# A change to a kernel

A Trainium2 kernel in raw Bass for eight cores. Each change is traced through the code before it is run; then its result is given, and at the end why.

## The inputs

From the reference program:

~~~python
D_MODEL = 1024
BATCH = 8
SEQ = 4096
DEPTH = 1
MIX_WIDTH = D_MODEL
HG_HEADS = 4
HG_DK = 128
HG_DV = 128
HG_KEY_WIDTH = HG_HEADS * HG_DK
HG_VAL_WIDTH = HG_HEADS * HG_DV
HG_CHUNK = 64
ATT_HEADS = 8
ATT_KV_HEADS = 2
ATT_GROUP = ATT_HEADS // ATT_KV_HEADS
ATT_HD = 64
ATT_Q_WIDTH = ATT_HEADS * ATT_HD
ATT_KV_WIDTH = ATT_KV_HEADS * ATT_HD
WINDOW = 128
ATT_BLOCK = 128
HG_COLS = 2 * HG_KEY_WIDTH + 2 * HG_VAL_WIDTH
ATT_COLS = ATT_Q_WIDTH + 2 * ATT_KV_WIDTH
IN_COLS = HG_COLS + ATT_COLS
D_FF = 2816
CONV_W = 3
EPS = 1e-6
def setup_inputs(seed: int = 0) -> dict:
    key = jax.random.key(seed)
    ks = jax.random.split(key, 16)
    f32 = jnp.float32
    nrm = lambda k, shape, s: jax.random.normal(k, shape, f32) * s
    return {
        "x": jax.random.normal(ks[0], (BATCH, SEQ, D_MODEL), f32),
        "norm_mix_w": 1.0 + nrm(ks[1], (DEPTH, D_MODEL), 0.02),
        "w_in": nrm(ks[2], (DEPTH, D_MODEL, IN_COLS), D_MODEL ** -0.5),
        "b_attn": nrm(ks[3], (DEPTH, ATT_COLS), 0.02),
        "lb_logits": nrm(ks[4], (DEPTH + 1, HG_KEY_WIDTH), 0.1),
        "hg_norm_w": 1.0 + nrm(ks[5], (DEPTH, HG_DV), 0.02),
        "sinks": nrm(ks[6], (DEPTH, ATT_HEADS), 0.5),
        "w_out": nrm(ks[7], (DEPTH, MIX_WIDTH, D_MODEL), MIX_WIDTH ** -0.5),
        "norm_ffn_w": 1.0 + nrm(ks[8], (DEPTH, D_MODEL), 0.02),
        "w_gate": nrm(ks[9], (DEPTH, D_MODEL, D_FF), D_MODEL ** -0.5),
        "w_up": nrm(ks[10], (DEPTH, D_MODEL, D_FF), D_MODEL ** -0.5),
        "conv_w": nrm(ks[11], (DEPTH, CONV_W, D_FF), CONV_W ** -0.5),
        "conv_b": nrm(ks[12], (DEPTH, D_FF), 0.02),
        "w_down": nrm(ks[13], (DEPTH, D_FF, D_MODEL), D_FF ** -0.5),
        "final_norm_w": 1.0 + nrm(ks[14], (D_MODEL,), 0.02),
    }
~~~

## The kernel

This version passes the check below. Parts that the changes do not touch are left out, as marked.

~~~python
import os
from contextlib import ExitStack
import numpy as np
import concourse.bass as bass
import concourse.mybir as mybir
from concourse.bass_utils import run_bass_kernel_spmd
F32 = mybir.dt.float32
BF16 = mybir.dt.bfloat16
ALU = mybir.AluOpType
AF = mybir.ActivationFunctionType
P = 128
D = 1024
KC = 8
T = 512
NSUB = 4
SEQ = 4096
DFF = 2816
NFC = 22
INC = 2816
EPS = 1e-6
NW = 11
WSLOT = 2048
C_LBL = 0
C_HGW = 8
C_SINK = 9
C_BQ = 17
C_BK = 21
C_CW = 22
C_CB = 88
C_BV = 110
NCST = 238
def _tiles(specs):
    out, o = [], 0
    for (a, b) in specs:
        out.append((o, a, b))
        o += a * b
    return out
W_IN_FM = [512, 1024, 1536, 0]
W_IN_HI = 2048
W_IN_AKAV = 2560
W_IN_TILES = _tiles([(KC, 256)] * 8 + [(4, 512)] * 2 + [(KC, 256)])
W_OUT_TILES = _tiles([(4, 512)] * 4)
W_GU_TILES = _tiles([(KC, 256)] * 11)
W_DOWN_SPECS = [(nh, fg, 4 if fg < 5 else 2) for nh in range(2) for fg in range(6)]
W_DOWN_TILES = _tiles([(a, 512) for (_, _, a) in W_DOWN_SPECS])
DOWN_TILES = [(4, 0), (4, 4), (4, 8), (4, 12), (4, 16), (2, 20)]
NT = SEQ // T
SC_Q = 128 ** -0.5
N_DOWN = len(W_DOWN_TILES)
N_OUT = len(W_OUT_TILES)
N_GU = 2 * len(W_GU_TILES)
IN_CH = ["g0", "g1", "g2", "g3", "f0", "ak", "f1", "aq0", "f2", "aq1", "f3", "av", "aq2", "aq3",
         "q0", "q1", "q2", "q3", "hi0", "hi1", "hi2", "hi3"]
IN_W = [2, 3, 0, 10, 4, 1, 5, 6, 7, 8, 9]
IN_SEQ = IN_CH[:16] + ["T0", "T1"] + IN_CH[16:]
IN_BANKS = [(0, 2, 3, 6, 7)[i % 5] for i in range(14)] + [0, 3, 1, 2, 0, 3, 0, 3, 0, 3]
N_IN = len(IN_CH)
def in_bank(name):
    return IN_BANKS[IN_SEQ.index(name)]
def last_in_bank(bank, end=len(IN_SEQ)):
    had = [IN_SEQ[i] for i in range(end) if IN_BANKS[i] == bank]
    return had[-1] if had else None
def in_tile(name):
    kind, i = name.rstrip("0123"), int(name[-1]) if name[-1].isdigit() else 0
    return {"f": 0, "g": 2, "aq": 4, "q": 6}[kind] + i // 2 if kind in ("f", "g", "aq", "q") else {"hi": 8, "ak": 10, "av": 10}[kind]
def w_base(t):
    return 0 if t == 0 else len(IN_W) + N_OUT + N_GU + (t - 1) * (len(IN_W) + N_DOWN + N_OUT + N_GU)
def w_in_at(t, tile):
    return w_base(t) + IN_W.index(tile)
def w_down_at(t, nh, ti):
    if t + 1 == NT:
        return w_base(NT) + nh * 6 + ti
    return w_base(t + 1) + len(IN_W) + nh * (6 + N_OUT) + ti
def w_out_at(t, i):
    return w_base(t) + len(IN_W) + (6 if t > 0 else 0) + i
def w_gu_at(t, g, up):
    return w_base(t) + len(IN_W) + (N_DOWN if t > 0 else 0) + N_OUT + 2 * g + up
def n_s(t, s):
    return 4 * t + s + 1
def n_in(t, name):
    return N_IN * t + IN_CH.index(name) + 1
def n_c(t, c):
    return NFC * t + c + 1
def n_kv(t, s, ci):
    return 8 * t + 2 * s + ci + 1
def n_u(t, s, kvh):
    return 8 * t + 2 * s + kvh + 1
def n_down(t, nh, pair, ti, si):
    return 48 * t + ((nh * 2 + pair) * 6 + ti) * 2 + si + 1
def n_dend(t, nh, pair, si):
    return n_down(t, nh, pair, 5, si) if (t, nh) != (NT - 1, 1) else n_down(t, nh, pair, 2 + 3 * si, 1)
def n_dadd(t, nh, pair, si):
    return 8 * t + (nh * 2 + pair) * 2 + si + 1
def blocks_of(t, s):
    return [(1, 1)] if t == 0 and s == 0 else [(0, s), (1, 1 + s)]
def input_stage(t):
    def ch(*names):
        for n in names:
            yield ("T", t, int(n[1])) if n[0] == "T" else ("in", t, n)
    yield from ch("g0", "g1", "g2", "g3", "f0", "ak", "f1", "aq0")
    yield ("fx", t, 0)
    yield from ch("f2", "aq1")
    yield ("fx", t, 1)
    yield from ch("f3", "av", "aq2")
    yield ("fx", t, 2)
    yield from ch("aq3")
    yield ("fx", t, 3)
    yield from ch("q0")
    yield ("sc", t, 0)
    yield from ch("q1", "T0", "T1")
    yield ("am", t, 0)
    yield from ch("q2")
    for s in range(3):
        yield ("pv", t, s, 0)
        yield ("pv", t, s, 1)
        yield ("sc", t, s + 1)
        yield from ch(("q3", "hi1", "hi3")[s])
        yield ("am", t, s + 1)
        yield ("aT", t, s)
        if s < 2:
            yield from ch(("hi0", "hi2")[s])
def down_groups(t):
    for nh in range(2):
        for pair in range(2):
            if (t, nh) == (NT - 1, 1):
                order = [(ti, si) for si in range(2) for ti in range(6)]
            else:
                order = [(ti, si) for ti in range(6) for si in range(2)]
            for ti, si in order:
                r = [("dn", t, nh, pair, ti, si)]
                if ti == 5:
                    r.append(("da", t, nh, pair, si))
                yield r
def mixer_stage(t):
    groups = down_groups(t - 1) if t > 0 else iter(())
    def dn(n):
        for _ in range(n):
            yield from next(groups, [])
    def at(kind, *which):
        yield (kind, t) + which
    yield from dn(2)
    yield from at("pv", 3, 0)
    yield from at("pv", 3, 1)
    yield from dn(2)
    yield from at("kv", 0, 0)
    yield from at("S", 0)
    yield from dn(1)
    yield from at("aT", 3)
    yield from at("keep")
    yield from dn(2)
    yield from at("o", 0)
    yield from dn(1)
    yield from at("one", 0)
    yield from at("kv", 0, 1)
    yield from dn(2)
    yield from at("mx", 0)
    yield from dn(2)
    for s in range(1, NSUB):
        yield from at("kv", s, 0)
        yield from at("S", s)
        yield from at("op", s - 1)
        yield from at("o", s)
        yield from dn(1)
        yield from at("one", s)
        yield from at("kv", s, 1)
        yield from at("n2q", s - 1)
        yield from dn(2)
        yield from at("mx", s)
        if s < NSUB - 1:
            yield from dn(4)
            yield from at("n2s", s - 1)
            yield from dn(2)
            yield from at("n2b", s - 1)
            yield from dn(3)
    yield from dn(2)
    yield from at("n2s", 2)
    yield from at("op", 3)
    yield from at("n2q", 3)
    yield from at("n2b", 2)
    yield from dn(5)
    yield from at("n2s", 3)
    yield from at("n2b", 3)
    yield from dn(2)
def ffn_stage(t):
    side = {}
    def put(rnd, *piece):
        side.setdefault(rnd, []).append(piece)
    for s in range(NSUB):
        if t > 0:
            put(2 * s, "fq", t - 1, s)
            put(2 * s + 1, "fs", t - 1, s)
            put(2 * s + 2, "st", t - 1, s)
        if t + 1 < NT:
            put(2 * s + 5, "x", t + 1, s)
            put(3 * s + 8, "n1q", t + 1, s)
            put(3 * s + 9, "n1s", t + 1, s)
            put(3 * s + 11, "n1b", t + 1, s)
    for i in range(NFC + 2):
        if i < NFC:
            yield ("gu", t, i)
            yield ("cva", t, i)
        if 0 <= i - 1 < NFC:
            yield ("cvb", t, i - 1)
        if 0 <= i - 2 < NFC:
            yield ("cvd", t, i - 2)
        yield from side.get(i, [])
def plan():
    for s in range(NSUB + 2):
        if s < NSUB:
            yield ("n1q", 0, s)
        if 1 <= s <= NSUB:
            yield ("n1s", 0, s - 1)
            yield ("n1b", 0, s - 1)
    yield ("masks", 0)
    for t in range(NT):
        yield from input_stage(t)
        yield from mixer_stage(t)
        yield from ffn_stage(t)
    for r in down_groups(NT - 1):
        yield from r
        if r[-1][0] == "da" and r[-1][2] == 1:
            s = 2 * r[-1][3] + r[-1][4]
            yield ("fq", NT - 1, s)
            yield ("fs", NT - 1, s)
            yield ("st", NT - 1, s)
def build_nc():
    nc = bass.Bass("TRN2", target_bir_lowering=False)
    x_d = nc.dram_tensor("x", [SEQ, D], F32, kind="ExternalInput").ap()
    win_d = nc.dram_tensor("w_in", [P, KC * INC], F32, kind="ExternalInput").ap()
    wout_d = nc.dram_tensor("w_out", [P, KC * D], F32, kind="ExternalInput").ap()
    wg_d = nc.dram_tensor("w_gate", [P, KC * DFF], F32, kind="ExternalInput").ap()
    wu_d = nc.dram_tensor("w_up", [P, KC * DFF], F32, kind="ExternalInput").ap()
    wd_d = nc.dram_tensor("w_down", [P, NFC * D], F32, kind="ExternalInput").ap()
    nw_d = nc.dram_tensor("nw3", [P, 3, D], F32, kind="ExternalInput").ap()
    cst_d = nc.dram_tensor("cst", [P, NCST], F32, kind="ExternalInput").ap()
    out_d = nc.dram_tensor("out", [SEQ, D], F32, kind="ExternalOutput").ap()
    scr_cols = KC * INC + KC * D + 2 * KC * DFF + NFC * D
    scr_d = nc.dram_tensor("wscr", [P, scr_cols], BF16, kind="Internal").ap()
    stream = []
    copy_at, copies = {}, 0
    def stream_add(mat, src, tiles, ti):
        nonlocal copies
        o, a, b = tiles[ti]
        first = (mat, ti) not in copy_at
        if first:
            copy_at[mat, ti] = copies
            copies += a * b
        stream.append((src[:, o:o + a * b], a, b, copy_at[mat, ti], first))
    for t in range(NT + 1):
        if t < NT:
            for i in IN_W:
                stream_add("in", win_d, W_IN_TILES, i)
        if t > 0:
            for i in range(6):
                stream_add("down", wd_d, W_DOWN_TILES, i)
        if t < NT:
            for i in range(N_OUT):
                stream_add("out", wout_d, W_OUT_TILES, i)
        if t > 0:
            for i in range(6, 12):
                stream_add("down", wd_d, W_DOWN_TILES, i)
        if t < NT:
            for g in range(len(W_GU_TILES)):
                stream_add("gate", wg_d, W_GU_TILES, g)
                stream_add("up", wu_d, W_GU_TILES, g)
    wb_with, wb_count, copied_by = [], [0] * NW, {}
    for j, (_, _, _, at, first) in enumerate(stream):
        if first:
            wb_count[j % NW] += 1
            copied_by[at] = j
        wb_with.append(wb_count[j % NW])
    with ExitStack() as es:
        def sb(name, shape, dt):
            return es.enter_context(nc.sbuf_tensor(name, shape, dt))
        def sem(name):
            return es.enter_context(nc.semaphore(name))
        xt = [sb(f"xt{i}", [P, NSUB, D], F32) for i in range(2)]
        ubf = [sb(f"ubf{i}", [P, D], BF16) for i in range(2)]
        uT = sb("uT", [P, KC, T], BF16)
        wsl = [sb(f"wsl{i}", [P, WSLOT], BF16) for i in range(NW)]
        nw3 = sb("nw3s", [P, 3, D], F32)
        cst = sb("csts", [P, NCST], F32)
        stat = sb("stat", [P, 64], F32)
        cns = sb("cns", [P, 40], F32)
# ... lines 285 to 302 left out
        t1 = sb("t1", [P, 512], F32)
# ... lines 304 to 306 left out
        PT = [sb(f"PT{i}", [P, 2, 512], BF16) for i in range(2)]
# ... lines 308 to 313 left out
        ps_all = es.enter_context(nc.psum_tensor("ps", [P, 8, 512], F32))
# ... lines 315 to 320 left out
        def psb(i):
            return ps[i].bitcast(BF16).rearrange("p (c t) -> p c t", t=P)
        def heads(ap):
            return ap.rearrange("p (h t) -> p h t", t=P)
        lb, oml = cns[:, 0:4], cns[:, 4:8]
        esink, bq8, tmp4 = cns[:, 12:20], cns[:, 20:24], cns[:, 24:28]
        lnoml, nhalf = cns[:, 28:32], cns[:, 32:33]
# ... lines 328 to 332 left out
        d_cst, d_nw, d_nw2 = sem("d_cst"), sem("d_nw"), sem("d_nw2")
# ... lines 334 to 336 left out
        d_w = [sem(f"d_w{i}") for i in range(NW)]
        d_wc = [sem(f"d_wc{i}") for i in range(NW)]
        d_wb = [sem(f"d_wb{i}") for i in range(NW)]
# ... lines 340 to 344 left out
        a_c0, a_cst = sem("a_c0"), sem("a_cst")
# ... lines 346 to 351 left out
        v_c0, v_cst, v_mask = sem("v_c0"), sem("v_cst"), sem("v_mask")
# ... lines 353 to 355 left out
        v_sT, v_st, v_S, v_t1, v_mx = sem("v_sT"), sem("v_st"), sem("v_S"), sem("v_t1"), sem("v_mx")
# ... lines 357 to 374 left out
        def read_out(t, name):
            kind, i = name.rstrip("0123"), int(name[-1]) if name[-1].isdigit() else 3
            if kind == "ak":
                return a_ak, t + 1
            if kind == "T":
                return a_ktok, 2 * t + i + 1
            return {"f": a_fA, "av": v_va, "aq": a_aq, "q": v_q, "g": a_gs, "hi": a_vt}[kind], n_s(t, i)
        def bank_free(t, name):
            i = IN_SEQ.index(name)
            prev = last_in_bank(IN_BANKS[i], i)
            if prev:
                return read_out(t, prev)
            if i == 0 or i > 4 or t == 0:
                return None
            return [None, (a_sl, n_c(t - 1, 20)), (v_act, n_c(t - 1, 20)), (a_sl, n_c(t - 1, 21)), (v_act, n_c(t - 1, 21))][i]
        def score_bank(kvh):
            return (4, 6)[kvh]
        def pv_bank(kvh):
            return (2, 1)[kvh]
        def gu_banks(c):
            return ((6, 7), (4, 5), (2, 3))[c % 3]
        def casts_until(step):
            kind, t = step[0], step[1]
            if kind == "n1q" and t == 0:
                return (2, 3, 5, 7)[step[2]]
            if kind == "in":
                return w_in_at(t, in_tile(step[2])) + NW
            if kind == "dn" and t == 0 and step[2] == 0 and step[3] == 1 and step[5] == 0:
                return w_down_at(t, 1, step[4]) + 1
            if kind == "op" and t == 0:
                return w_out_at(t, 0) + NW
            if kind == "gu" and step[2] % 2 == 0:
                return w_gu_at(t, step[2] // 2, 0) + NW
            return 0
        def wtile(j):
            _, a, b, _, _ = stream[j]
            return wsl[j % NW][:, 0:a * b].rearrange("p (a b) -> p a b", b=b)
        def landing(j):
            if stream[j][4]:
                return d_wc[j % NW], 16 * wb_with[j]
            return d_w[j % NW], 16 * (j // NW + 1 - wb_with[j])
        def cols(s):
            return slice(s * P, (s + 1) * P)
        block = es.enter_context(nc.Block())
        @block.tensor
        def _(e):
            landed = set()
            def weights(j):
                if j not in landed:
                    landed.add(j)
                    e.wait_ge(*landing(j))
                return wtile(j)
            def norm_T(src, bank, done):
                pv = psb(bank)
                for c in range(KC):
                    i = e.transpose(out=pv[:, c, :], in_=src[:, c * P:(c + 1) * P], identity=ident[:])
                i.then_inc(done, 1)
            for step in plan():
# ... lines 433 to 581 left out
                elif kind == "op":
                    s = step[2]
                    e.wait_ge(v_mx, n_s(t, s))
                    e.wait_ge(a_mxb, n_s(t, s))
                    for nh in range(2):
# ... lines 587 to 603 left out
                elif kind == "gu":
# ... lines 605 to 615 left out
                    else:
                        e.wait_ge(v_c2, n_c(t, c - 3))
                    for up, bank in ((0, bg), (1, bu)):
                        if c >= 3 and up:
                            e.wait_ge(v_act, n_c(t, c - 3))
                        w = weights(w_gu_at(t, c // 2, up))
                        for kc in range(KC):
                            m = e.matmul(ps[bank], lhsT=w[:, kc, cols(c % 2)], rhs=vT[:, kc, :], start=(kc == 0), stop=(kc == KC - 1))
                        m.then_inc(p_u if up else p_g, 1)
        @block.scalar
        def _(e):
            def square(xin, ub, n, done):
                e.activation(out=ub[:], in_=xin, func=AF.Square, accum_out=stat[:, n:n + 1]).then_inc(done, 1)
            e.wait_ge(v_c0, 1)
            e.activation(out=tmp4, in_=tmp4, func=AF.Exp).then_inc(a_c0, 1)
            e.wait_ge(v_cst, 1)
            e.activation(out=lnoml, in_=oml, func=AF.Ln)
            e.activation(out=esink, in_=cst[:, C_SINK:C_SINK + 8], func=AF.Exp).then_inc(a_cst, 1)
            for step in plan():
                kind, t = step[0], step[1]
                xb = t % 2
                if kind == "n1q":
                    s = step[2]
                    if t == 0:
                        e.wait_ge(d_x0[s], 16)
                    else:
                        e.wait_ge(d_x[xb][s], 16 * ((t + 1) // 2))
                    if s >= 2:
                        e.wait_ge(p_n1, n_s(t, s - 2))
                    elif t > 0:
                        e.wait_ge(p_n2, n_s(t - 1, s + 2))
                    square(xt[xb][:, s, :], ubf[s % 2], 4 * s, a_q1)
                elif kind == "n1b":
                    s = step[2]
                    e.wait_ge(p_n1, n_s(t, s))
                    e.activation(out=uT[:, :, cols(s)], in_=psb(s % 2), func=AF.Copy).then_inc(a_n1, 1)
                elif kind == "in":
                    name = step[2]
# ... lines 654 to 656 left out
                    if ch == "f":
                        e.wait_ge(p_in, n_in(t, name))
                        e.activation(out=fA[h], in_=src, func=AF.Exp, scale=-1.0).then_inc(a_fA, 1)
                        e.wait_ge(a_fA, n_s(t, h))
                        e.activation(out=fB[h], in_=fA[h], func=AF.Ln, bias=1.0).then_inc(a_fB, 1)
                        e.activation(out=eb[:, h, :], in_=fA[h], func=AF.Ln, scale=lb[:, h:h + 1], bias=1.0).then_inc(a_fC, 1)
                    elif ch == "g":
                        e.wait_ge(p_in, n_in(t, name))
                        e.activation(out=gsil[:, h, :], in_=src, func=AF.Silu).then_inc(a_gs, 1)
                    elif ch == "aq":
                        e.wait_ge(p_in, n_in(t, name))
                        e.activation(out=aqT[:, h, :], in_=src, func=AF.Identity, scale=0.125, bias=bq8[:, h:h + 1]).then_inc(a_aq, 1)
                    elif ch == "hi":
                        e.wait_ge(p_in, n_in(t, name))
                        e.activation(out=vtok[:, h, :], in_=src, func=AF.Copy).then_inc(a_vt, 1)
                    elif ch == "ak":
                        e.wait_ge(p_in, n_in(t, name))
                        e.activation(out=akT[:, P:5 * P], in_=src, func=AF.Identity, bias=bk).then_inc(a_ak, 1)
                elif kind == "fx":
                    h = step[2]
                    e.wait_ge(v_fB, n_s(t, h))
                    e.activation(out=fB[h], in_=fB[h], func=AF.Exp, scale=-1.0, bias=lnoml[:, h:h + 1]).then_inc(a_fX, 1)
                    e.activation(out=eb[:, h, :], in_=eb[:, h, :], func=AF.Exp).then_inc(a_eb, 1)
                elif kind == "T":
                    i = step[2]
                    e.wait_ge(p_T, 2 * t + i + 1)
                    e.activation(out=ktok[:, 2 * i:2 * i + 2, :].rearrange("p s (h t) -> p (s h) t", t=P), in_=psb(in_bank(f"T{i}")), func=AF.Copy).then_inc(a_ktok, 1)
                elif kind == "sc":
                    s = step[2]
                    for kvh in range(2):
                        b0 = score_bank(kvh)
                        e.wait_ge(p_as, n_u(t, s, kvh))
                        if t == 0 and s == 0:
                            e.activation(out=PT[kvh][:, 1], in_=ps[b0 + 1], func=AF.Exp).then_inc(a_P, 1)
                        else:
                            e.activation(out=PT[kvh][:], in_=ps_all[:, b0:b0 + 2, :], func=AF.Exp).then_inc(a_P, 1)
                elif kind == "aT":
                    s = step[2]
                    e.wait_ge(p_aT, n_s(t, s))
                    e.activation(out=mixA[:, :, cols(s)], in_=psb(1)[:, 0:4, :], func=AF.Copy).then_inc(a_mxb, 1)
                elif kind == "keep":
                    e.wait_ge(p_as, n_u(t, 3, 1))
                    e.activation(out=akT[:, 0:P], in_=akT[:, 4 * P:5 * P], func=AF.Copy).then_inc(a_akc, 1)
                elif kind == "kv":
                    n = n_kv(t, *step[2:])
                    e.wait_ge(v_S, n)
                    e.activation(out=Sbf[n % 3][:], in_=Sst[:], func=AF.Copy).then_inc(a_Sbf, 1)
                elif kind == "o":
                    s = step[2]
                    e.wait_ge(p_o, n_s(t, s))
                    e.activation(out=sq[:], in_=ps[7], func=AF.Square).then_inc(a_osq, 1)
                elif kind == "one":
                    s = step[2]
                    e.wait_ge(p_one, n_s(t, s))
                    e.activation(out=rs[:], in_=ps[6], func=AF.Ln, scale=1.0 / P, bias=EPS).then_inc(a_rl, 1)
                    e.wait_ge(a_rl, n_s(t, s))
                    e.activation(out=rs[:], in_=rs[:], func=AF.Exp, scale=-0.5).then_inc(a_rs, 1)
                elif kind == "fq":
                    s = step[2]
# ... lines 716 to 718 left out
                    else:
                        e.wait_ge(p_n2, n_s(min(t + 1, NT - 1), s + 2))
                    square(xt[xb][:, s, :], ubf[s % 2], 32 + 4 * s, a_qf)
                elif kind == "n2q":
# ... lines 723 to 727 left out
                elif kind == "n2b":
                    s = step[2]
                    e.wait_ge(p_n2, n_s(t, s))
                    e.activation(out=vT[:, :, cols(s)], in_=psb(1), func=AF.Copy).then_inc(a_n2, 1)
                elif kind == "cva":
                    c = step[2]
# ... lines 734 to 737 left out
                    e.activation(out=cA[c % 2], in_=src, func=AF.Identity, scale=convw[:, c, 2:3], bias=convb[:, c:c + 1])
                    if c == 0 and t > 0:
                        e.wait_ge(g_b2, t)
                    e.activation(out=carry[:, c, :], in_=src[:, T - 2:T], func=AF.Copy).then_inc(a_cy, 1)
                elif kind == "cvb":
                    c = step[2]
                    e.wait_ge(v_bd, n_c(t, c))
                    if c >= 2:
                        e.wait_ge(v_act, n_c(t, c - 2))
                    e.activation(out=slb[c % 2][:], in_=cA[c % 2], func=AF.Silu).then_inc(a_sl, 1)
        @block.vector
        def _(e):
            e.wait_ge(d_cst, 16)
            e.tensor_tensor(out=tmp4, in0=cst[:, C_LBL + 4:C_LBL + 8], in1=cst[:, C_LBL:C_LBL + 4], op=ALU.subtract).then_inc(v_c0, 1)
            e.wait_ge(a_c0, 1)
            e.tensor_scalar_add(out=lb, in0=tmp4, scalar1=1.0).then_inc(v_c0, 1)
            e.wait_ge(v_c0, 2)
            e.reciprocal(out=lb, in_=lb).then_inc(v_c0, 1)
            e.wait_ge(v_c0, 3)
            e.tensor_tensor(out=oml, in0=tmp4, in1=lb, op=ALU.mult).then_inc(v_cst, 1)
            e.tensor_scalar_mul(out=bq8, in0=cst[:, C_BQ:C_BQ + 4], scalar1=0.125).then_inc(v_cst, 1)
            for step in plan():
                kind, t = step[0], step[1]
                xb = t % 2
                if kind == "masks":
                    e.wait_ge(g_am, 1)
                    e.tensor_copy(out=amask[:, 0], in_=stmp[:]).then_inc(v_mask, 1)
                    e.wait_ge(g_am, 2)
                    e.tensor_copy(out=amask[:, 1], in_=stmp[:]).then_inc(v_mask, 1)
                    e.wait_ge(g_cst, 1)
                elif kind in ("n1s", "n2s"):
                    s = step[2]
                    if kind == "n1s" and t == 0 and s == 0:
                        e.wait_ge(d_nw, 16)
                    if kind == "n2s" and t == 0 and s == 0:
                        e.wait_ge(d_nw2, 16)
                    ready, done, nw, n = (g_r1, v_n1, 0, 4 * s + 1) if kind == "n1s" else (g_r2, v_n2, 1, 16 + 4 * s + 1)
                    e.wait_ge(ready, n_s(t, s))
                    e.scalar_tensor_tensor(out=ubf[s % 2][:], in0=xt[xb][:, s, :], scalar=stat[:, n:n + 1], in1=nw3[:, nw, :], op0=ALU.mult, op1=ALU.mult).then_inc(done, 1)
                elif kind == "in":
                    name = step[2]
# ... lines 779 to 781 left out
                    if ch == "f":
                        e.wait_ge(a_fC, n_s(t, h))
                        e.tensor_tensor(out=eb[:, h, :], in0=eb[:, h, :], in1=fB[h], op=ALU.subtract).then_inc(v_fC, 1)
                        e.wait_ge(v_fC, n_s(t, h))
                        e.tensor_tensor_scan(out=eb[:, h, :], data0=scanmask[:], data1=eb[:, h, :], initial=0.0, op0=ALU.mult, op1=ALU.add).then_inc(v_fD, 1)
                        e.wait_ge(v_fD, n_s(t, h))
                        e.tensor_tensor(out=fB[h], in0=fB[h], in1=eb[:, h, :], op=ALU.add).then_inc(v_fB, 1)
                    elif ch == "q":
                        e.wait_ge(p_in, n_in(t, name))
                        e.wait_ge(a_eb, n_s(t, h))
                        e.scalar_tensor_tensor(out=qtT[:, h, :], in0=src, scalar=SC_Q, in1=eb[:, h, :], op0=ALU.mult, op1=ALU.mult).then_inc(v_q, 1)
                    elif ch == "av":
                        e.wait_ge(p_in, n_in(t, name))
                        if t > 0:
                            e.wait_ge(g_va0, t)
                        for s in range(NSUB):
                            e.tensor_tensor(out=vaug[:, 1 + s, :, 0:64], in0=src[:, cols(s)].rearrange("p (a d) -> p a d", d=64), in1=bv, op=ALU.add).then_inc(v_va, 1)
                elif kind == "fx":
                    h = step[2]
                    e.wait_ge(a_fX, n_s(t, h))
                    e.tensor_tensor(out=ktT[:, h, :], in0=fA[h], in1=fB[h], op=ALU.mult).then_inc(v_kt, 1)
                elif kind == "am":
                    s = step[2]
                    for kvh in range(2):
# ... lines 806 to 808 left out
                        else:
                            pt, am = PT[kvh][:].rearrange("p m q -> p (m q)"), amask[:].rearrange("p m h q -> p (m h q)")
                        e.tensor_tensor(out=pt, in0=pt, in1=am, op=ALU.mult).then_inc(v_P, 1)
                elif kind == "pv":
                    s, kvh = step[2:]
# ... lines 814 to 816 left out
                    e.wait_ge(p_pv, n)
                    e.tensor_tensor(out=dn, in0=pvv[:, :, 64], in1=esink[:, kvh * 4:kvh * 4 + 4], op=ALU.add).then_inc(v_den, 1)
                    e.wait_ge(v_den, n)
                    e.reciprocal(out=dn, in_=dn).then_inc(v_rec, 1)
                    e.wait_ge(v_rec, n)
                    e.tensor_tensor(out=oatt[:, kvh * 256:(kvh + 1) * 256].rearrange("p (h d) -> p h d", d=64), in0=pvv[:, :, 0:64],
                                    in1=dn.unsqueeze(2).to_broadcast([P, 4, 64]), op=ALU.mult).then_inc(v_oa, 1)
                elif kind == "S":
                    s = step[2]
                    e.wait_ge(p_S, n_s(t, s))
                    e.tensor_tensor(out=sTm[s % 2][:], in0=heads(ps[6]), in1=hmask[:].unsqueeze(1).to_broadcast([P, 4, P]), op=ALU.mult).then_inc(v_sT, 1)
                elif kind == "kv":
                    s, ci = step[2:]
# ... lines 830 to 833 left out
                        e.wait_ge(v_S, n - 1)
                    e.tensor_tensor(out=stmp[:], in0=heads(ps[2]), in1=Sst[:], op=ALU.add).then_inc(v_st, 1)
                    if n > 1:
                        e.wait_ge(a_Sbf, n - 1)
                    e.wait_ge(v_st, n)
                    e.tensor_tensor(out=Sst[:], in0=stmp[:], in1=eb[:, :, last:last + 1].to_broadcast([P, 4, P]), op=ALU.mult).then_inc(v_S, 1)
                elif kind == "mx":
                    s = step[2]
                    e.wait_ge(a_rs, n_s(t, s))
                    e.tensor_tensor(out=t1[:], in0=ps[7], in1=rs[:], op=ALU.mult).then_inc(v_t1, 1)
                    e.wait_ge(v_t1, n_s(t, s))
                    e.scalar_tensor_tensor(out=mixH[:, :, cols(s)], in0=heads(t1[:]), scalar=hgw, in1=gsil[:, :, cols(s)], op0=ALU.mult, op1=ALU.mult).then_inc(v_mx, 1)
                elif kind == "da":
                    nh, pair, si = step[2:]
                    xs = xt[xb][:, pair * 2 + si, nh * 512:(nh + 1) * 512]
                    e.wait_ge(p_dn, n_dend(t, nh, pair, si))
                    e.tensor_tensor(out=xs, in0=ps[(0, 3)[si]], in1=xs, op=ALU.add).then_inc(v_down, 1)
                elif kind == "op":
                    s = step[2]
# ... lines 853 to 856 left out
                elif kind == "fs":
                    s = step[2]
                    xin = xt[xb][:, s, :]
                    e.wait_ge(g_rf, n_s(t, s))
                    e.scalar_tensor_tensor(out=xin, in0=xin, scalar=stat[:, 32 + 4 * s + 1:32 + 4 * s + 2], in1=nw3[:, 2, :], op0=ALU.mult, op1=ALU.mult).then_inc(v_fin, 1)
                elif kind == "cvb":
                    c = step[2]
                    src, ca = ps[gu_banks(c)[0]], cA[c % 2]
                    e.wait_ge(a_cy, n_c(t, c))
                    e.scalar_tensor_tensor(out=ca[:, 1:T], in0=src[:, 0:T - 1], scalar=convw[:, c, 1:2], in1=ca[:, 1:T], op0=ALU.mult, op1=ALU.add).then_inc(v_c1, 1)
                    e.wait_ge(v_c1, n_c(t, c))
                    e.scalar_tensor_tensor(out=ca[:, 2:T], in0=src[:, 0:T - 2], scalar=convw[:, c, 0:1], in1=ca[:, 2:T], op0=ALU.mult, op1=ALU.add).then_inc(v_c2, 1)
                    if c == 0 and t > 0:
                        e.wait_ge(g_b2, t)
                    e.tensor_tensor(out=ca[:, 0:2], in0=ca[:, 0:2], in1=bnd[:, 1:3, c], op=ALU.add).then_inc(v_bd, 1)
                elif kind == "cvd":
                    c = step[2]
                    e.wait_ge(p_u, n_c(t, c))
                    e.wait_ge(a_sl, n_c(t, c))
                    e.tensor_tensor(out=actT[:, c, :], in0=ps[gu_banks(c)[1]], in1=slb[c % 2][:], op=ALU.mult).then_inc(v_act, 1)
        @block.gpsimd
        def _(e):
            asked = 0
            def cast(until):
                nonlocal asked
                for j in range(asked, min(until, len(stream))):
                    src, a, b, at, first = stream[j]
                    slot = j % NW
                    if first:
                        if j >= NW:
                            e.wait_ge(*done_with[j - NW])
                            if stream[j - NW][4]:
                                e.wait_ge(d_wb[slot], 16 * wb_with[j - NW])
                        e.dma_start(out=wsl[slot][:, 0:a * b], in_=src).then_inc(d_wc[slot], 16)
                asked = max(asked, min(until, len(stream)))
            def rstd(n, have, e1, r1, count):
                e.wait_ge(have, count)
                e.tensor_scalar(out=stat[:, n + 1:n + 2], in0=stat[:, n:n + 1], scalar1=1.0 / D, scalar2=EPS, op0=ALU.mult, op1=ALU.add).then_inc(e1, 1)
                e.wait_ge(e1, count)
                e.tensor_tensor(out=stat[:, n + 1:n + 2], in0=stat[:, n + 1:n + 2], in1=nhalf, op=ALU.pow).then_inc(r1, 1)
            def x_load(t, s):
                r0 = t * T + s * P
                if t >= 2:
                    e.wait_ge(d_o[t % 2][s], 16 * (t // 2))
                e.dma_start(out=xt[t % 2][:, s, :], in_=x_d[r0:r0 + P, :]).then_inc(d_x[t % 2][s], 16)
            cast(1)
            e.memset(nhalf, -0.5)
            e.memset(ident[:], 1.0).then_inc(g_ms, 1)
            e.wait_ge(g_ms, 1)
            e.affine_select(out=ident[:], in_=ident[:], pattern=[[-1, P]], compare_op=ALU.is_equal, fill=0.0, base=0, channel_multiplier=1).then_inc(g_id, 1)
            for step in plan():
                kind, t = step[0], step[1]
                cast(casts_until(step))
                if kind == "masks":
                    cast(NW)
                    e.memset(scanmask[:], 1.0)
                    e.memset(stmp[:], 1.0).then_inc(g_ms, 1)
# ... lines 914 to 936 left out
                elif kind == "keep":
                    e.wait_ge(p_pv, 8 * t + 8)
                    e.tensor_copy(out=vaug[:, 0], in_=vaug[:, 4]).then_inc(g_va0, 1)
                    if t > 0:
                        e.wait_ge(v_bd, n_c(t - 1, NFC - 1))
                        e.wait_ge(a_cy, n_c(t - 1, NFC - 1))
                        e.tensor_tensor(out=bnd[:, 0, :], in0=carry[:, :, 0], in1=convw[:, :, 0], op=ALU.mult).then_inc(g_b1, 1)
                        e.tensor_tensor(out=bnd[:, 1, :], in0=carry[:, :, 1], in1=convw[:, :, 1], op=ALU.mult).then_inc(g_b1, 1)
                        e.tensor_tensor(out=bnd[:, 2, :], in0=carry[:, :, 1], in1=convw[:, :, 0], op=ALU.mult)
                        e.wait_ge(g_b1, 2 * t)
# ... lines 947 to 952 left out
                elif kind == "x":
                    x_load(t, step[2])
        @block.sync
        def _(e):
            e.dma_start(out=xt[0][:, 0, :], in_=x_d[0:P, :]).then_inc(d_x0[0], 16)
            e.dma_start(out=cst[:], in_=cst_d).then_inc(d_cst, 16)
            e.dma_start(out=nw3[:, 0, :], in_=nw_d[:, 0, :]).then_inc(d_nw, 16)
            for s in range(1, NSUB):
                e.dma_start(out=xt[0][:, s, :], in_=x_d[s * P:(s + 1) * P, :]).then_inc(d_x0[s], 16)
            for j, (_, a, b, at, first) in enumerate(stream):
                slot = j % NW
                if j == 4:
                    e.dma_start(out=nw3[:, 1:3, :], in_=nw_d[:, 1:3, :]).then_inc(d_nw2, 16)
                tile, copy = wsl[slot][:, 0:a * b], scr_d[:, at:at + a * b]
                if first:
                    e.wait_ge(*landing(j))
                    e.dma_start(out=copy, in_=tile).then_inc(d_wb[slot], 16)
                else:
                    e.wait_ge(*done_with[j - NW])
                    if stream[j - NW][4]:
                        e.wait_ge(d_wb[slot], 16 * wb_with[j - NW])
                    by = copied_by[at]
                    e.wait_ge(d_wb[by % NW], 16 * wb_with[by])
                    e.dma_start(out=tile, in_=copy).then_inc(d_w[slot], 16)
            for s in range(NSUB):
                r0 = (NT - 1) * T + s * P
                e.wait_ge(v_fin, n_s(NT - 1, s))
                e.dma_start(out=out_d[r0:r0 + P, :], in_=xt[(NT - 1) % 2][:, s, :]).then_inc(d_ol[s], 16)
            for s in range(NSUB):
                e.wait_ge(d_o[0][s], 16 * (NT // 2))
                e.wait_ge(d_o[1][s], 16 * (NT // 2 - 1))
                e.wait_ge(d_ol[s], 16)
    return nc
# ... lines 986 to 1011 left out
    nw3 = np.stack([np.asarray(norm_mix_w, f)[0], np.asarray(norm_ffn_w, f)[0], np.asarray(final_norm_w, f)], 0)
    shared["nw3"] = np.ascontiguousarray(np.broadcast_to(nw3[None], (P, 3, D)))
    cst = np.zeros((P, NCST), f)
# ... lines 1015 to 1029 left out
def kernel(x, norm_mix_w, w_in, b_attn, lb_logits, hg_norm_w, sinks, w_out,
           norm_ffn_w, w_gate, w_up, conv_w, conv_b, w_down, final_norm_w):
    x = np.asarray(x, np.float32)
    B = x.shape[0]
# ... lines 1034 to 1044 left out
~~~

## The check

Each version is built for the chip and then run in the instruction-level simulator with its race detector on. The run must end, and the outputs must be finite and agree with the reference within bounds. A version can fail by a data race, a semaphore race, a deadlock, NaN or inf, wrong values, a read of memory that it has not written, or a refusal by the build. The simulator fills memory that was never written with NaN and refuses most reads of bytes that still belong to an earlier tile. The race detector takes semaphore waits and drains, with what follows from them, as order. Queue order serves between TensorE's matmuls and transposes, except in the row-tile case below; on another engine it does not order a compute instruction's write after an earlier compute instruction's read, whatever the distance. It also counts as data races, when nothing orders them, two engines on one PSUM bank and 32-partition quadrant, reads included; two matmuls from different row tiles of one tiling mode into one bank and quadrant; and two Pool instructions in which different Q7 cores both read or both write the same 16 partitions, the cores being counted from each operand's start partition. A wait on an engine's compute instruction covers its earlier compute instructions. Most reads of SBUF or PSUM bytes last written under another tensor's name are refused, padding included.

## Change 1, to the kernel above

~~~diff
--- before.py
+++ after.py
@@ -19,6 +19,7 @@
 INC = 2816
 EPS = 1e-6
 NW = 11
+LAG = 3
 WSLOT = 2048
 C_LBL = 0
 C_HGW = 8
@@ -131,8 +132,43 @@
                 if ti == 5:
                     r.append(("da", t, nh, pair, si))
                 yield r
+def first_mixer(t):
+    def at(kind, *which):
+        yield (kind, t) + which
+    yield from at("pv", 3, 0)
+    yield from at("pv", 3, 1)
+    for s in range(NSUB):
+        yield from at("kv", s, 0)
+        yield from at("S", s)
+        if s == 0:
+            yield from at("aT", 3)
+            yield from at("keep")
+        yield from at("kv", s, 1)
+        if s >= 1:
+            yield from at("mx", s - 1)
+        if s == 3:
+            yield from at("n2s", 0)
+        if s >= 2:
+            yield from at("op", s - 2)
+        yield from at("o", s)
+        yield from at("one", s)
+        if s == 3:
+            yield from at("n2b", 0)
+        if s >= 2:
+            yield from at("n2q", s - 2)
+    yield from at("mx", 3)
+    yield from at("n2s", 1)
+    yield from at("op", 2)
+    yield from at("n2b", 1)
+    yield from at("n2q", 2)
+    yield from at("op", 3)
+    yield from at("n2s", 2)
+    yield from at("n2b", 2)
+    yield from at("n2q", 3)
+    yield from at("n2s", 3)
+    yield from at("n2b", 3)
 def mixer_stage(t):
-    groups = down_groups(t - 1) if t > 0 else iter(())
+    groups = down_groups(t - 1)
     def dn(n):
         for _ in range(n):
             yield from next(groups, [])
@@ -191,10 +227,11 @@
             put(2 * s + 1, "fs", t - 1, s)
             put(2 * s + 2, "st", t - 1, s)
         if t + 1 < NT:
-            put(2 * s + 5, "x", t + 1, s)
-            put(3 * s + 8, "n1q", t + 1, s)
-            put(3 * s + 9, "n1s", t + 1, s)
-            put(3 * s + 11, "n1b", t + 1, s)
+            put(2 * s + 8, "x", t + 1, s)
+            first = (11, 14, 16, 18)[s]
+            put(first, "n1q", t + 1, s)
+            put(first + 1, "n1s", t + 1, s)
+            put(first + 3, "n1b", t + 1, s)
     for i in range(NFC + 2):
         if i < NFC:
             yield ("gu", t, i)
@@ -214,7 +251,7 @@
     yield ("masks", 0)
     for t in range(NT):
         yield from input_stage(t)
-        yield from mixer_stage(t)
+        yield from mixer_stage(t) if t > 0 else first_mixer(t)
         yield from ffn_stage(t)
     for r in down_groups(NT - 1):
         yield from r
@@ -237,15 +274,16 @@
     scr_cols = KC * INC + KC * D + 2 * KC * DFF + NFC * D
     scr_d = nc.dram_tensor("wscr", [P, scr_cols], BF16, kind="Internal").ap()
     stream = []
-    copy_at, copies = {}, 0
+    copy_at, uses, copies = {}, {}, 0
     def stream_add(mat, src, tiles, ti):
         nonlocal copies
         o, a, b = tiles[ti]
-        first = (mat, ti) not in copy_at
-        if first:
+        use = uses[mat, ti] = uses.get((mat, ti), 0) + 1
+        if use == 1:
             copy_at[mat, ti] = copies
             copies += a * b
-        stream.append((src[:, o:o + a * b], a, b, copy_at[mat, ti], first))
+        back = 1 + ti % 3 if mat == "up" else 1
+        stream.append((src[:, o:o + a * b], a, b, copy_at[mat, ti], use <= back, use == back))
     for t in range(NT + 1):
         if t < NT:
             for i in IN_W:
@@ -263,11 +301,14 @@
             for g in range(len(W_GU_TILES)):
                 stream_add("gate", wg_d, W_GU_TILES, g)
                 stream_add("up", wu_d, W_GU_TILES, g)
-    wb_with, wb_count, copied_by = [], [0] * NW, {}
-    for j, (_, _, _, at, first) in enumerate(stream):
-        if first:
-            wb_count[j % NW] += 1
+    cast_with, wb_with, copied_by = [], [], {}
+    cast_count, wb_count = [0] * NW, [0] * NW
+    for j, (_, _, _, at, cast_it, back) in enumerate(stream):
+        cast_count[j % NW] += cast_it
+        wb_count[j % NW] += back
+        if back:
             copied_by[at] = j
+        cast_with.append(cast_count[j % NW])
         wb_with.append(wb_count[j % NW])
     with ExitStack() as es:
         def sb(name, shape, dt):
@@ -396,23 +437,25 @@
         def casts_until(step):
             kind, t = step[0], step[1]
             if kind == "n1q" and t == 0:
-                return (2, 3, 5, 7)[step[2]]
+                return (0, 1, 2, 4)[step[2]]
             if kind == "in":
                 return w_in_at(t, in_tile(step[2])) + NW
-            if kind == "dn" and t == 0 and step[2] == 0 and step[3] == 1 and step[5] == 0:
-                return w_down_at(t, 1, step[4]) + 1
+            if kind == "dn" and step[3] == 1 and step[5] == 0 and t + 1 < NT and (step[2] == 0 or step[4] >= 3):
+                return w_down_at(t, step[2], step[4]) + NW
             if kind == "op" and t == 0:
                 return w_out_at(t, 0) + NW
+            if kind == "n2q" and step[2] == 3:
+                return w_out_at(t, 3) + NW + 1
             if kind == "gu" and step[2] % 2 == 0:
                 return w_gu_at(t, step[2] // 2, 0) + NW
             return 0
         def wtile(j):
-            _, a, b, _, _ = stream[j]
+            _, a, b = stream[j][:3]
             return wsl[j % NW][:, 0:a * b].rearrange("p (a b) -> p a b", b=b)
         def landing(j):
             if stream[j][4]:
-                return d_wc[j % NW], 16 * wb_with[j]
-            return d_w[j % NW], 16 * (j // NW + 1 - wb_with[j])
+                return d_wc[j % NW], 16 * cast_with[j]
+            return d_w[j % NW], 16 * (j // NW + 1 - cast_with[j])
         def cols(s):
             return slice(s * P, (s + 1) * P)
         block = es.enter_context(nc.Block())
@@ -626,15 +669,16 @@
         def _(e):
             def square(xin, ub, n, done):
                 e.activation(out=ub[:], in_=xin, func=AF.Square, accum_out=stat[:, n:n + 1]).then_inc(done, 1)
-            e.wait_ge(v_c0, 1)
-            e.activation(out=tmp4, in_=tmp4, func=AF.Exp).then_inc(a_c0, 1)
-            e.wait_ge(v_cst, 1)
-            e.activation(out=lnoml, in_=oml, func=AF.Ln)
-            e.activation(out=esink, in_=cst[:, C_SINK:C_SINK + 8], func=AF.Exp).then_inc(a_cst, 1)
             for step in plan():
                 kind, t = step[0], step[1]
                 xb = t % 2
-                if kind == "n1q":
+                if kind == "masks":
+                    e.wait_ge(v_c0, 1)
+                    e.activation(out=tmp4, in_=tmp4, func=AF.Exp).then_inc(a_c0, 1)
+                    e.wait_ge(v_cst, 2)
+                    e.activation(out=lnoml, in_=oml, func=AF.Ln)
+                    e.activation(out=esink, in_=cst[:, C_SINK:C_SINK + 8], func=AF.Exp).then_inc(a_cst, 1)
+                elif kind == "n1q":
                     s = step[2]
                     if t == 0:
                         e.wait_ge(d_x0[s], 16)
@@ -747,19 +791,19 @@
                     e.activation(out=slb[c % 2][:], in_=cA[c % 2], func=AF.Silu).then_inc(a_sl, 1)
         @block.vector
         def _(e):
-            e.wait_ge(d_cst, 16)
-            e.tensor_tensor(out=tmp4, in0=cst[:, C_LBL + 4:C_LBL + 8], in1=cst[:, C_LBL:C_LBL + 4], op=ALU.subtract).then_inc(v_c0, 1)
-            e.wait_ge(a_c0, 1)
-            e.tensor_scalar_add(out=lb, in0=tmp4, scalar1=1.0).then_inc(v_c0, 1)
-            e.wait_ge(v_c0, 2)
-            e.reciprocal(out=lb, in_=lb).then_inc(v_c0, 1)
-            e.wait_ge(v_c0, 3)
-            e.tensor_tensor(out=oml, in0=tmp4, in1=lb, op=ALU.mult).then_inc(v_cst, 1)
-            e.tensor_scalar_mul(out=bq8, in0=cst[:, C_BQ:C_BQ + 4], scalar1=0.125).then_inc(v_cst, 1)
             for step in plan():
                 kind, t = step[0], step[1]
                 xb = t % 2
                 if kind == "masks":
+                    e.wait_ge(d_cst, 16)
+                    e.tensor_tensor(out=tmp4, in0=cst[:, C_LBL + 4:C_LBL + 8], in1=cst[:, C_LBL:C_LBL + 4], op=ALU.subtract).then_inc(v_c0, 1)
+                    e.wait_ge(a_c0, 1)
+                    e.tensor_scalar_add(out=lb, in0=tmp4, scalar1=1.0).then_inc(v_c0, 1)
+                    e.wait_ge(v_c0, 2)
+                    e.reciprocal(out=lb, in_=lb).then_inc(v_c0, 1)
+                    e.wait_ge(v_c0, 3)
+                    e.tensor_tensor(out=oml, in0=tmp4, in1=lb, op=ALU.mult).then_inc(v_cst, 1)
+                    e.tensor_scalar_mul(out=bq8, in0=cst[:, C_BQ:C_BQ + 4], scalar1=0.125).then_inc(v_cst, 1)
                     e.wait_ge(g_am, 1)
                     e.tensor_copy(out=amask[:, 0], in_=stmp[:]).then_inc(v_mask, 1)
                     e.wait_ge(g_am, 2)
@@ -840,6 +884,8 @@
                 elif kind == "mx":
                     s = step[2]
                     e.wait_ge(a_rs, n_s(t, s))
+                    if s > 0:
+                        e.wait_ge(v_mx, n_s(t, s - 1))
                     e.tensor_tensor(out=t1[:], in0=ps[7], in1=rs[:], op=ALU.mult).then_inc(v_t1, 1)
                     e.wait_ge(v_t1, n_s(t, s))
                     e.scalar_tensor_tensor(out=mixH[:, :, cols(s)], in0=heads(t1[:]), scalar=hgw, in1=gsil[:, :, cols(s)], op0=ALU.mult, op1=ALU.mult).then_inc(v_mx, 1)
@@ -880,12 +926,12 @@
             def cast(until):
                 nonlocal asked
                 for j in range(asked, min(until, len(stream))):
-                    src, a, b, at, first = stream[j]
+                    src, a, b, _, cast_it, _ = stream[j]
                     slot = j % NW
-                    if first:
+                    if cast_it:
                         if j >= NW:
                             e.wait_ge(*done_with[j - NW])
-                            if stream[j - NW][4]:
+                            if stream[j - NW][5]:
                                 e.wait_ge(d_wb[slot], 16 * wb_with[j - NW])
                         e.dma_start(out=wsl[slot][:, 0:a * b], in_=src).then_inc(d_wc[slot], 16)
                 asked = max(asked, min(until, len(stream)))
@@ -899,7 +945,6 @@
                 if t >= 2:
                     e.wait_ge(d_o[t % 2][s], 16 * (t // 2))
                 e.dma_start(out=xt[t % 2][:, s, :], in_=x_d[r0:r0 + P, :]).then_inc(d_x[t % 2][s], 16)
-            cast(1)
             e.memset(nhalf, -0.5)
             e.memset(ident[:], 1.0).then_inc(g_ms, 1)
             e.wait_ge(g_ms, 1)
@@ -959,21 +1004,25 @@
             e.dma_start(out=nw3[:, 0, :], in_=nw_d[:, 0, :]).then_inc(d_nw, 16)
             for s in range(1, NSUB):
                 e.dma_start(out=xt[0][:, s, :], in_=x_d[s * P:(s + 1) * P, :]).then_inc(d_x0[s], 16)
-            for j, (_, a, b, at, first) in enumerate(stream):
+            def write_back(j):
+                _, a, b, at, _, back = stream[j]
+                if back:
+                    if j < len(IN_W):
+                        e.wait_ge(*landing(len(IN_W) - 1))
+                    e.wait_ge(*landing(j))
+                    e.dma_start(out=scr_d[:, at:at + a * b], in_=wsl[j % NW][:, 0:a * b]).then_inc(d_wb[j % NW], 16)
+            e.dma_start(out=nw3[:, 1:3, :], in_=nw_d[:, 1:3, :]).then_inc(d_nw2, 16)
+            for j, (_, a, b, at, cast_it, _) in enumerate(stream):
                 slot = j % NW
-                if j == 4:
-                    e.dma_start(out=nw3[:, 1:3, :], in_=nw_d[:, 1:3, :]).then_inc(d_nw2, 16)
-                tile, copy = wsl[slot][:, 0:a * b], scr_d[:, at:at + a * b]
-                if first:
-                    e.wait_ge(*landing(j))
-                    e.dma_start(out=copy, in_=tile).then_inc(d_wb[slot], 16)
-                else:
+                if not cast_it:
                     e.wait_ge(*done_with[j - NW])
-                    if stream[j - NW][4]:
+                    if stream[j - NW][5]:
                         e.wait_ge(d_wb[slot], 16 * wb_with[j - NW])
                     by = copied_by[at]
                     e.wait_ge(d_wb[by % NW], 16 * wb_with[by])
-                    e.dma_start(out=tile, in_=copy).then_inc(d_w[slot], 16)
+                    e.dma_start(out=wsl[slot][:, 0:a * b], in_=scr_d[:, at:at + a * b]).then_inc(d_w[slot], 16)
+                if j >= LAG:
+                    write_back(j - LAG)
             for s in range(NSUB):
                 r0 = (NT - 1) * T + s * P
                 e.wait_ge(v_fin, n_s(NT - 1, s))
~~~

### Trace

1. Hunks in order.
- `LAG = 3`.
- `first_mixer(t)`: a new step order for t=0. `mixer_stage` loses its t=0 case.
- `ffn_stage`: x loads move to rounds 8, 10, 12, 14; n1q to 11, 14, 16, 18, with n1s one round later and n1b three later.
- `stream` gains a field: `use <= back` (cast) and `use == back` (write back); `back` is 1 to 3 for "up", else 1.
- `cast_with` and `wb_with` split; `landing` uses `cast_with`.
- `casts_until`: new limits at n1q, dn and n2q.
- Scalar and vector constants move into "masks"; the scalar wait becomes `v_cst` 2.
- mx gains a wait on `v_mx`.
- Pool casts on `cast_it`; `cast(1)` is removed.
- Sync: write-backs lag by three, and `nw3[:, 1:3]` loads earlier.

2. Stream values. "up" tile 0 is cast and written back at t=0. Tile 1 is cast at t=0 and t=1 and written back at t=1. Tile 2 is cast three times, with the write-back at t=2. `copied_by[at]` is therefore the last cast, and the first reload is one t later, about 50 stream entries on. For a load, `16 * (j // NW + 1 - cast_with[j])` is the number of non-cast uses of the slot including j. Both counts agree.

3. Can a cast or load overwrite a slot still being written back? Pool waits `done_with[j - NW]` and, `if stream[j - NW][5]`, `d_wb`. Sync has the same pair. A tile cast but not written back is read only by the PE, so `done_with` suffices. The increments on `d_wc` stay ordered: the next cast into a slot follows `done_with`, after the PE's landing wait, and follows `d_wb` where sync also reads. This respects the Trainium skill's DMA page, by which only the full 16 means that all data landed.

4. Can sync lock up through the lag? Write-back j-11 is issued at sync's step j-8, earlier than load j. The first eleven write-backs wait `landing(len(IN_W) - 1)`, which is landing 10. Pool issues casts 0 to 3 by the four n1q steps, and 4 to 10 by `cast(NW)` in masks, none needing a write-back. Cast 11 comes at g2 and waits done 0 and write-back 0, both reachable by then. The last three stream entries are not written back, so the missing tail of the loop loses nothing.

5. Do the Pool cast limits demand a tile before its reader runs? Offsets are within t=1: inputs 0-10, down 11-16, out 17-20, down 21-26, gate/up from 27.
- dn nh=0, pair 1, ti=0 asks j up to 21, needing done 10; ti=5 asks up to 26, needing done 15, the previous down tile. Good.
- nh=1, pair 1, ti=3 asks up to 34, of which only 30 and 32 are cast past the down tiles: 30 needs all the out tiles 17-20, and 32 needs done 21 (nh=1, ti=0). Is op(3) earlier in the plan? The dn counts sum to 12, 24, 36, 39, then 41 before op(3). This group has index 36+6=42, after op(3) and n2q(3). That closes it.
- n2q(3) asks up to offset 31, needing done 20, the last out tile, read by op(3) earlier.
- At t=0, op(0) asks up to 21, needing done 10; n2q(3) asks up to 25, needing done 14, after op(3).
- gu with c=2g and g above 0 asks up to w_gu+10, needing at most the previous up tile, finished at gu c-1. Each up tile is requested before its use: up1 at t=1 is offset 30, inside n2q(3)'s reach.

6. Constants. ACT and DVE both run n1q/n1s/n1b for t=0 before masks, and none of these reads `lb`, `oml` or `bq8`. In masks, DVE increments `v_c0`, ACT answers `a_c0`, DVE reaches `v_cst` 2, and ACT goes on. DVE next waits `g_am`, a Pool matter independent of ACT in the printed lines; lines 914 to 936 are left out. `lnoml` is read in fx after an `a_fA` wait, which covers ACT's earlier write. `nhalf`, used by rstd, is written by Pool at the start.

7. ffn shifts. n1q(2) at 16 needs p_n1(0), and n1b(0) is at 14. n1q(3) at 18 needs p_n1(1), and n1b(1) is at 17. At round 17 the list holds n1b(1) then n1s(2). The last, n1b(3) at 21, is below 24. x at 8 waits for the store issued at round 2, and x(3) at 14 for the one at round 8. Banks 0 and 1 lie outside `gu_banks`.

8. first_mixer, states. For s=1, kv gives n=3, then n=4 before o(1), which reads states 2 and 3. With `Sbf[n % 3]`, n=4 occupies slot 1 while the states read occupy slots 2 and 0. n=5 overwrites slot 2, but its PE product follows o(1), and ACT waits `v_S`, which depends on it. `sTm[s % 2]` is rewritten after `p_S`, itself after o(s-2) on the PE.

9. first_mixer, mx. For s=2 the order is kv, S, kv, mx(1), op(0), o(2), one(2). mx(2) rewrites `t1` while mx(1)'s second instruction reads it, and DVE queue order does not settle that. Previously op(s-1), ahead of o(s), carried `v_mx` into the chain; now only op(s-2) is ahead. `e.wait_ge(v_mx, n_s(t, s - 1))` settles it.

10. The same lost link concerns bank 7: may o(2) overwrite what mx(1) reads? mx(1) precedes in the plan, but DVE and PE need a wait. PE's o lines are left out, so no order can be claimed or denied. A `v_t1` wait there would also protect `rs`, since one(s) on ACT follows `p_one`. The addition in mx is what would be needed if o waits only for the first mx instruction. S(s) against ACT's read of bank 6 likewise rests on unseen PE waits, though one(s-1) still precedes it as before.

11. Cycles at t=0. DVE at s=3 takes mx(2), n2s(0), op(1); n2s(0) needs Pool's n2q(0), which needs ACT after one(2), all earlier. n2q(2) writes `ubf[0]` after n2b(0); n2q(3) follows n2b(1). PE's bank 1 for n2b(0) is ordered after aT(3) on ACT, through n2q(0), `g_r2` and `v_n2`. No circular wait appears. op's PE banks and its DVE lines are left out.

12. Weighing: stream counts, cast limits and sync lag all close, the tightest being group 42 against op(3). The riskiest new access is mx's rewrite of `t1`, closed by the new `v_mx` wait. The residual risk is a bank 7 data race between o(s) and mx(s-1), depending on unseen lines. The forecast is a pass.

Verdict before the run: it passes the check (chance of passing: 73 in 100).

### Result

The version passed the check. It also gave the right result on a Trainium2 chip.

## Why change 1 passed

A near version failed with a data race:

~~~text
RaceCondition: Single-core race (core 0)
WRITE(t1) without proper synchronization with prior op READ(t1) which is DVE instruction #95, but this WRITE is only synchronized with DVE instructions through #94.
Prior Instruction I-13226 : DVE TensorScalarPtr out=[dt.bfloat16@uT_set+256:[[4096, 128], [512, 4], [1, 128]]] in=[dt.float32@t1_set:[[512, 128], [1, 512]], dt.float32@csts_set+8:[[238, 128], [1, 1]], dt.float32@gsil_set+256:[[2048, 128], [512, 4], [1, 128]]] op0=AluOpType.mult reverse0=False op1=AluOpType.mult reverse1=False apply_transpose=False is_tensor_scalar_addr=False is_scalar_tensor_tensor=True is_tensor_tensor_scan=False negate_second_output=False  update:S[v_mx]++1
[cut]
~~~

From that version to this one:

~~~diff
--- before.py
+++ after.py
@@ -885,4 +885,6 @@
                     s = step[2]
                     e.wait_ge(a_rs, n_s(t, s))
+                    if s > 0:
+                        e.wait_ge(v_mx, n_s(t, s - 1))
                     e.tensor_tensor(out=t1[:], in0=ps[7], in1=rs[:], op=ALU.mult).then_inc(v_t1, 1)
                     e.wait_ge(v_t1, n_s(t, s))
~~~

The change is most easily broken at `t1` in `first_mixer`. The first "mx" instruction writes `t1` and the second reads it. The check's rule, from its text, is that queue order on the Vector engine does not order a write after an earlier read.

Most "mx" steps are covered by "kv". Between mx(1) and mx(2), kv(3,0) runs `e.wait_ge(v_st, n)` on a later Vector instruction, which covers mx(1). Between mx(2) and mx(3) stand only n2s(0) and op(1) on that engine, with no "kv". op(1) makes PE wait for `v_mx` of s=1 only. In `mixer_stage`, kv(s,0) stands between mx(s-1) and mx(s), so its `v_st` wait covers every pair; `op(s - 1)` also stood ahead of `o(s)`, so the wait for a_rs likely carried `v_mx` of s-1 as well. `first_mixer` puts mx(s-1) after both kv steps of s, so no kv is left between mx(2) and mx(3).

The added `e.wait_ge(v_mx, n_s(t, s - 1))` makes mx(3) wait for mx(2)'s read.

The near version lacks that line. Its message names I-13226, reading `t1`, with `gsil_set+256`, which is `cols(2)`: mx(2)'s second instruction. The message does not print the write. In the printed lines only mx writes `t1` by name, and the one added wait stands just before mx(3)'s first instruction, so that is the write. It was ordered only through #94, the instruction just before that read, which is mx(2)'s first and is covered by the `v_t1` wait. The near version's behaviour on the chip: not run.

The trace in hindsight. Step 9 decided it, with the right buffer, rule and closing line but the wrong pair. It is false where it says "mx(2) rewrites `t1` while mx(1)'s second instruction reads it, and DVE queue order does not settle that": the `v_st` wait of kv(3,0) already covers mx(1). The open pair was mx(2) and mx(3). The step names only op(s-1) as the earlier link and passes over the kv steps, which decide which pairs stay covered.

Recounted and right: stream offsets, group 42 against op(3) after 41 groups, and the round numbers of step 7.

Step 8 (Sbf readers) and step 10 (bank 7, bank 6) rested on left-out PE lines, as did step 11's ubf order in part. The passing run settles bank 7 for the checker: no race was reported between o(s) and mx(s-1).

To carry over. When a reordering moves a cross-engine step that carried a semaphore between two same-engine uses of a scratch buffer, check each consecutive pair for a remaining wait covering the earlier read, the last pair included, where neighbouring steps that supplied waits may be gone.
